# A change to a kernel

A Trainium2 kernel in raw Bass. Each change is traced through the code before it is run; then its result is given, and at the end why.

## The inputs

From the reference program:

~~~python
D_MODEL = 1024
BATCH = 1
SEQ = 256
DEPTH = 1
CHUNK = 64
RET_HEADS = 4
RET_HEAD_DIM = D_MODEL // 8
RET_WIDTH = RET_HEADS * RET_HEAD_DIM
POOL_WINDOWS = (2, 4, 8, 16)
POOL_GROUPS = len(POOL_WINDOWS)
POOL_GROUP_DIM = D_MODEL // 8
POOL_WIDTH = POOL_GROUPS * POOL_GROUP_DIM
MIX_WIDTH = RET_WIDTH + POOL_WIDTH
IN_WIDTH = 4 * RET_WIDTH + POOL_WIDTH
D_FF = ((8 * D_MODEL // 3 + 127) // 128) * 128
CONV_WIDTH = 3
ROPE_BASE = 10000.0
LN_EPS = 1e-5
RMS_EPS = 1e-6
DEEPNORM_ALPHA = (2.0 * DEPTH) ** 0.25
DEEPNORM_BETA = (8.0 * DEPTH) ** -0.25
Q_BLOCK = 128
HG_HEADS = 8
HG_DK = 128
HG_DV = D_MODEL // HG_HEADS
HG_KW = HG_HEADS * HG_DK
HG_VW = HG_HEADS * HG_DV
FOX_HEADS = 8
FOX_DH = 128
FOX_W = FOX_HEADS * FOX_DH
MEM_LEN = 256
MEM_HEADS = 4
MEM_DH = D_MODEL // MEM_HEADS
D_FF_2 = 2816
N_BRANCH = 2
EPS = 1e-6
IN_SPLITS = [HG_KW, HG_KW, HG_VW, HG_VW, FOX_W, FOX_W, FOX_W, FOX_HEADS, N_BRANCH * D_MODEL]
IN_COLS = sum(IN_SPLITS)
def setup_inputs(seed=0):
    out = dict(first_inputs(seed))
    for name, value in second_inputs(seed + 1).items():
        if name != "x":
            out[name + "_2"] = value
    return out
def setup_inputs(seed=0):
    import zlib
    import numpy as np
    out = dict(_drawn_inputs(seed))
    spreads = {}
    factors = {'conv_b': 8.0, 'b_gate_2': 8.0, 'ffn2_pre_g_2': 3.106, 'ffn2_post_g_2': 4.236}
    for name, (base, spread) in spreads.items():
        noise = np.random.default_rng([zlib.crc32(name.encode()), seed]).standard_normal(out[name].shape)
        drawn = base * np.exp(spread * noise) if base else spread * noise
        out[name] = __import__('jax').numpy.asarray(drawn.astype(out[name].dtype))
    for name, factor in factors.items():
        out[name] = (out[name] * factor).astype(out[name].dtype)
    return out
~~~

## The kernel

This version passes the check below. Parts that the changes do not touch are left out, as marked.

~~~python
from contextlib import ExitStack
import numpy as np
import concourse.bass as bass
from concourse import mybir
ALU = mybir.AluOpType
ACT = mybir.ActivationFunctionType
F32 = mybir.dt.float32
F32R = mybir.dt.float32r
BF16 = mybir.dt.bfloat16
U8 = mybir.dt.uint8
AX_X = mybir.AxisListType.X
P = 128
S = 256
TT = S // P
D = 1024
KC = D // P
NB = 512
RH = 4
# ... lines 19 to 21 left out
CHUNK = 64
WIDTHS = (2, 4, 8, 16)
HH = 8
HALF = HH // 2
# ... lines 26 to 29 left out
LEAD = 3
# ... lines 31 to 36 stand in the diff
NORMS = ("ret0", "ret1", "ret2", "ret3", "ln1", "ln2", "ffn1_pre", "ffn1_post", "mix_pre", "hg",
         "mem_kv", "mix_post", "mem_pre", "mem_post", "ffn2_pre", "ffn2_post")
# ... lines 39 to 42 left out
WIN2 = (("f", 1024), ("f", 1536), ("q", 0), ("q", 512), ("i", 2048), ("i", 2560),
# ... lines 44 to 46 left out
FROWS = 32 + HH
HG_STEPS = tuple((hf, lv) for hf in range(2) for lv in (0, *LEVELS, 128))
# ... lines 49 to 98 left out
    for tt in range(TT):
# ... lines 100 to 110 left out
        j, last = u // 2, u % 2 == 1
# ... lines 112 to 148 left out
PAIR = pair_plan()
AUX = aux_plan()
NS = {name: TT * n for n, name in enumerate(NORMS)}
NS["mix_half"] = NS["ret0"]
def build(nc, dram, out_dram):
    ctx = ExitStack()
    with ctx:
        nc_sem = {}
        def sem(name):
            if name not in nc_sem:
                nc_sem[name] = ctx.enter_context(nc.semaphore(name))
            return nc_sem[name]
# ... lines 161 to 163 left out
        def place(name, shape, dt, at):
            size = int(np.prod(shape[1:])) * {F32: 4, F32R: 4, BF16: 2, U8: 1}[dt]
            marks[name] = (at, at + size)
            assert base <= at and at + size <= top, (name, at, size, top)
            return nc.alloc_sbuf_tensor_at(name, shape, dt, offset=at)
        KB = 1024
# ... lines 170 to 176 left out
        gains = place("gains", [P, GSLOTS, D], F32, base + 128 * KB)
# ... lines 178 to 185 stand in the diff
            ("expsum", [P, HH, 2], F32), ("crossref", [P, HALF], F32)):
            small[name] = place(name, shape, dt, at)
            at = -(-marks[name][1] // 32) * 32
# ... lines 189 to 195 stand in the diff
        for name, shape, after in (("convw", [P, FC * 3], 0), ("convb", [P, FC], 288), ("pscale", [P, 4], 384),
                                   ("lbl", [P, 2, HH], 416), ("flb", [P, HH], 480), ("lb", [P, 4, HH], 512)):
# ... lines 198 to 204 left out
        conv = place("conv", [P, 2, 2, S], F32, area + 52 * KB)
# ... lines 206 to 225 left out
        pool_high = place("pool_high", [P, RH, S], F32R, area + 24 * KB)
# ... lines 227 to 238 stand in the diff
        stage = place("stage", [P, 2, TT, NB], F32, base + 104 * KB)
        fv = place("fv", [P, TT, D], F32, base + 104 * KB)
        ho = place("ho", [P, 2, TT, NB], F32, area)
        hg = place("hg", [P, TT, D], F32, area + 16 * KB)
        gate = [place("gate0", [P, TT, D], F32, area + 8 * KB),
                place("gate1", [P, TT, D], F32, area + 24 * KB)]
# ... lines 245 to 251 stand in the diff
        flog = place("flog", [P, TT, HH], F32, area + 62 * KB + 768)
        flabs = place("flabs", [P, TT, HH], F32, area + 62 * KB + 832)
        flmin = place("flmin", [P, TT, HH], F32, area + 62 * KB + 896)
        flogs = place("flogs", [P, TT, FROWS], F32, area + 63 * KB + 512)
        fcum = place("fcum", [FROWS, S], F32, area + 41 * KB)
        fones = place("fones", [FROWS, S], F32, area + 40 * KB)
# ... lines 258 to 286 left out
        mem_landed, out_stored, levels_landed = sem("mem_landed"), sem("out_stored"), sem("levels_landed")
        eps_ready = sem("eps_ready")
        roots_ready = sem("roots_ready")
        tile_done = sem("tile_done")
# ... lines 291 to 297 stand in the diff
        root_count = {key: n + 1 for n, key in enumerate(ROOT_ORDER)}
# ... lines 299 to 302 left out
        def x_at(name, tt, q=1):
            return x_count[name] - 2 * TT + 2 * tt + q + 1
        def normed_at(name, tt, q=1):
# ... lines 306 to 415 left out
        def _(pool):
# ... lines 417 to 424 left out
            by_head = lambda ap: ap.rearrange("p t (h d) -> p t h d", h=RH)
            def rotate(j, dst):
# ... lines 427 to 430 left out
                for tt in range(TT):
                    c4 = ropec[:, tt, :].unsqueeze(1).to_broadcast([P, RH, P])
                    pool.tensor_tensor(d4[:, tt], s4[:, tt], c4, ALU.mult).then_inc(rotated, 1)
                    for half in range(2):
                        o = slice(half * 64, half * 64 + 64)
                        i = slice(64 - half * 64, 128 - half * 64)
                        sn = ropes[:, tt, o].unsqueeze(1).to_broadcast([P, RH, 64])
                        pool.tensor_tensor(a4[:, tt, :, o], s4[:, tt, :, i], sn, ALU.mult).then_inc(rotated, 1)
# ... lines 439 to 445 stand in the diff
            pool.dma_start(small["flb"][:, :], dram["fox_f_bias_2"].partition_broadcast(P)).then_inc(consts2_landed, 16)
# ... lines 447 to 457 stand in the diff
                        .then_inc(mem_landed, 16)
# ... lines 459 to 461 left out
        def _(pe):
            done = [0]
            def unit(u, products, between=None):
                slot = u % SLOTS
                pe.wait_ge(unit_rest, u + 1)
                for n, (sh, sr, c, out, first, last) in enumerate(products):
# ... lines 468 to 472 left out
                    mm = pe.matmul(out, sr, wh, start=False, stop=last)
# ... lines 474 to 566 left out
            def aux(key):
                n, bank, used = AUX[key]
                assert n == done[0], (key, n, done[0])
                done[0] += 1
                if used:
                    pe.wait_ge(aux_taken[bank], used)
                return ps[:, bank, :]
# ... lines 574 to 763 left out
            def fox_logits(part):
# ... lines 765 to 768 left out
                for kc in range(4 * part, 4 * part + 4):
                    for tt in range(TT):
# ... lines 771 to 773 left out
                        mm = pe.matmul(o[:, 0:HH], xr, wf_parts[:, kc, 0:HH], start=False,
                                       stop=(kc == KC - 1 and tt == TT - 1), skip_group_check=True)
                if part:
                    mm.then_inc(aux_done, 1)
            def levels(n):
                hf, lv = HG_STEPS[n]
                pe.wait_ge(sem("level_ready"), n + 1)
                if lv == 0:
                    wait_taken(("qT", 2 * hf), ("qT", 2 * hf + 1))
# ... lines 783 to 807 stand in the diff
                for tt in range(TT):
                    out = aux(("hgo", hf, tt))
                    for h in range(HALF):
# ... lines 811 to 827 stand in the diff
                        mm = pe.matmul(o, fqT[:, n, tt * P:(tt + 1) * P], fkT[:, n, 0:w], start=False, stop=(tt == TT - 1))
                    mm.then_inc(aux_done, 1)
# ... lines 830 to 840 left out
            for u in range(36):
# ... lines 842 to 851 left out
                if u == 7:
                    out = aux(("flog", 1))
                    pe.wait_ge(sem("flog_ready"), 2)
                    for tt in range(TT):
                        mm = pe.transpose(out[0:FROWS, tt * P:(tt + 1) * P], flogs[:, tt, :], ident[:, :])
                    mm.then_inc(aux_done, 1)
# ... lines 858 to 867 stand in the diff
                    else:
# ... lines 869 to 873 left out
                for n in FOX_SLOT[u]:
                    if n == 0:
                        wait_taken(*((w + "T", g) for w in ("fq", "fk") for g in range(4)))
                        pe.wait_ge(sem("fcum_rest"), 2)
                        pe.wait_ge(consts1_landed, 16 * CONSTS1)
# ... lines 879 to 963 left out
        def _(act):
# ... lines 965 to 967 left out
            def step(ins):
                ins.then_inc(mine, 1)
                steps[0] += 1
            def settle():
                act.wait_ge(mine, steps[0])
# ... lines 973 to 990 left out
            def aux(key):
                n, bank, _ = AUX[key]
                act.wait_ge(aux_done, n + 1)
                return ps[:, bank, :]
            def group_to_high(key, dst):
# ... lines 996 to 998 left out
                act.activation(dst, src, ACT.Copy).then_inc(group_high, 1)
# ... lines 1000 to 1005 left out
            def take(key, dst, **how):
                _, bank, _ = AUX[key]
# ... lines 1008 to 1013 stand in the diff
                return pair_of[taken(name, j)[0]]
            def take_block(name, j, dst, func=ACT.Copy, **how):
                n, _ = taken(name, j)
                act.activation(dst, block_values(name, j), func, **how).then_inc(pair_taken[n], 1)
# ... lines 1018 to 1142 left out
                                   bias=small["convb"][:, f:f + 1]).then_inc(sem("conv_last"), 1)
# ... lines 1144 to 1215 left out
            def fox_log_sigmoids():
                act.wait_ge(aux_taken[AUX["flog", 0][1]], AUX["flog", 0][2] + 1)
                step(act.activation(flabs[:, :, :], flog[:, :, :], ACT.Abs))
                settle()
                act.activation(flabs[:, :, :], flabs[:, :, :], ACT.Exp, scale=-1.0).then_inc(sem("flog_exp"), 1)
                act.wait_ge(sem("flog_exp"), 1)
# ... lines 1222 to 1240 stand in the diff
                j, half = divmod(u, 2)
# ... lines 1242 to 1248 left out
                if u == 8:
                    act.wait_ge(sem("fcum_ready"), 1)
                    for c0, w in ((0, P), (P, S)):
                        act.activation(fbias[0:FROWS, c0:c0 + w], fcum[:, 0:w], ACT.Copy).then_inc(sem("fcum_high"), 1)
                if u == 5:
                    scaled("win2", j, stage[:, j % 2, :, :], ACT.Tanh, "mix_half", sem("q_tanh"))
                if half and j and WIN2[j - 1][0] in ("f", "q", "fq", "fk"):
# ... lines 1256 to 1265 stand in the diff
                        scaled("win2", j, stage[:, j % 2, :, :], ACT.Sigmoid)
# ... lines 1267 to 1269 left out
                    elif what == "g":
                        act.wait_ge(sem("level_exp"), len(HG_STEPS) - 2)
# ... lines 1272 to 1321 left out
                square_tile("mem_kv", tt, mem[:, tt, :], y[:, tt, :])
# ... lines 1323 to 1406 left out
        def _(vec):
# ... lines 1408 to 1410 left out
            def step(ins):
                ins.then_inc(mine, 1)
                steps[0] += 1
            def settle():
                vec.wait_ge(mine, steps[0])
# ... lines 1416 to 1434 left out
            def aux(key):
                n, bank, _ = AUX[key]
                vec.wait_ge(aux_done, n + 1)
                return ps[:, bank, :]
            def took(key, ins):
                ins.then_inc(aux_taken[AUX[key][1]], 1)
# ... lines 1441 to 1585 left out
            for tt in range(TT):
                at = (slice(None), slice(0, 4), slice(tt * P, (tt + 1) * P))
# ... lines 1588 to 1598 left out
            def conv_values(j):
                val, src = ((ps[:, UP1_BANKS[j] + g, :] if j >= TOKEN_UP1 else ps[:, 7 - g, :]).rearrange("p (c s) -> p c s", c=2)
                            for g in range(2))
# ... lines 1602 to 1610 stand in the diff
                            else:
# ... lines 1612 to 1619 left out
                ins = vec.tensor_tensor(conv[:, j % 2, :, :], convs[:, :, :], val, ALU.mult)
# ... lines 1621 to 1647 left out
            def ffn(u_name, d_name, h_name, pre, following):
# ... lines 1649 to 1658 left out
                def up_block(j):
                    split_to(UNIT[u_name] + 2 * j + 5)
                    values = block_values(u_name, j)[:, :, 256:NB]
                    for tt in range(TT):
                        silus[0] += 1
                        vec.wait_ge(sem("silu_done"), silus[0])
                        ins = vec.scalar_tensor_tensor(hid[:, j % 2, tt, :], values[:, tt, :], recips[:, c + tt:c + tt + 1],
# ... lines 1666 to 1682 left out
            lbl, lb = small["lbl"], small["lb"]
            vec.wait_ge(consts2_landed, 16 * CONSTS2)
            step(vec.tensor_tensor(lb[:, 2, :], lbl[:, 0, :], lbl[:, 1, :], ALU.max))
            settle()
            vec.tensor_tensor(lbl[:, :, :], lbl[:, :, :], lb[:, 2, :].unsqueeze(1).to_broadcast([P, 2, HH]),
                              ALU.subtract).then_inc(sem("lb_shifted"), 1)
# ... lines 1689 to 1692 left out
            settle()
# ... lines 1694 to 1701 stand in the diff
            post_norm("ffn1_post", 0.5, 0, "mix_pre")
# ... lines 1703 to 1714 left out
            def take_silu(j, d):
                for tt in range(TT):
# ... lines 1717 to 1771 stand in the diff
                    took(("lv", hf, 0, g), ins)
                settle()
                for g in range(2):
                    vec.wait_ge(aux_taken[AUX["lv", hf, 0, g][1]], AUX["lv", hf, 0, g][2] + 1)
            def fox_log_sigmoids():
# ... lines 1777 to 1782 left out
                for tt in range(TT):
                    ins = vec.scalar_tensor_tensor(flog[:, tt, :], z[:, tt, 1, :], factor[tt], flog[:, tt, :], ALU.mult, ALU.add)
# ... lines 1785 to 1787 left out
                vec.wait_ge(aux_taken[AUX["flog", 0][1]], AUX["flog", 0][2] + 1)
                step(vec.tensor_scalar(flmin[:, :, :], flog[:, :, :], 0.0, None, ALU.min))
                settle()
            for u in range(36):
                for n in HG_SLOT[u]:
                    hf, lv = HG_STEPS[n]
# ... lines 1794 to 1797 left out
                    elif n != 1:
# ... lines 1799 to 1806 stand in the diff
                        vec.tensor_tensor(flogs[:, :, c0:c0 + HH], flabs[:, :, :], flmin[:, :, :], ALU.subtract)\
                            .then_inc(sem("flog_ready"), 1)
# ... lines 1809 to 1815 stand in the diff
# ... lines 1816 to 1829 left out
                c = slice((j % 2) * NB, (j % 2 + 1) * NB)
# ... lines 1831 to 1838 stand in the diff
                        vec.wait_ge(sem("f_log"), k)
                    for g in range(2):
# ... lines 1841 to 1860 stand in the diff
                        vec.wait_ge(sem("level_ready"), n + 1)
                    place_scores(n)
                    if lv == 128:
# ... lines 1864 to 1870 stand in the diff
                        take_silu(j, stage[:, j % 2, :, :])
# ... lines 1872 to 1874 left out
                    elif what == "gate":
                        g = (j - 14) // 2
                        bias, values = gain(f"gate{g}")[:, c], block_values("win2", j)
                        for tt in range(TT):
                            ins = vec.scalar_tensor_tensor(gate[g][:, tt, c], values[:, tt, :], factor[tt], bias, ALU.mult, ALU.add)
                            if tt == 0:
                                step(ins)
                        took_block("win2", j, ins)
# ... lines 1883 to 1889 stand in the diff
                    for c0, w in ((0, P), (P, S)):
# ... lines 1891 to 2004 left out
# ... lines 2005 to 2022 stand in the diff
    full = np.where(seen, gamma[:, None, None] ** np.abs(i - j), 0.0) * P ** -0.5
# ... lines 2024 to 2045 left out
def kernel(**inputs):
    import concourse.bacc as _bacc
# ... lines 2048 to 2054 stand in the diff
    bias = np.asarray(inputs["b_gate_2"])[0]
# ... lines 2056 to 2063 left out
    arrays, dram = {}, {}
    for name, a in laid.items():
        a = np.ascontiguousarray(a)
        arrays[f"in_{name}_dram"] = a
        dram[name] = nc.dram_tensor(f"in_{name}_dram", a.shape, mybir.dt.from_np(a.dtype), kind="ExternalInput").ap()
# ... lines 2069 to 2072 stand in the diff
~~~

## The check

Each version is built for the chip and then run in the instruction-level simulator with its race detector on. The run must end, and the outputs must be finite and agree with the reference within bounds. A version can fail by a data race, a semaphore race, a deadlock, NaN or inf, wrong values, a read of memory that it has not written, or a refusal by the build. The simulator fills memory that was never written with NaN and refuses most reads of bytes that still belong to an earlier tile. The race detector takes semaphore waits and drains, with what follows from them, as order. Queue order serves between TensorE's matmuls and transposes, except in the row-tile case below; on another engine it does not order a compute instruction's write after an earlier compute instruction's read, whatever the distance. It also counts as data races, when nothing orders them, two engines on one PSUM bank and 32-partition quadrant, reads included; two matmuls from different row tiles of one tiling mode into one bank and quadrant; and two Pool instructions in which different Q7 cores both read or both write the same 16 partitions, the cores being counted from each operand's start partition. A wait on an engine's compute instruction covers its earlier compute instructions. Most reads of SBUF or PSUM bytes last written under another tensor's name are refused, padding included.

## Change 1, to the kernel above

~~~diff
--- before.py
+++ after.py
@@ -31,6 +31,18 @@
 WARM = (6, 4)
 GSLOTS = 3
 LEVELS = (1, 2, 4, 8, 16, 32, 64)
+MASK_AT = {0: 0}
+MASKS = P
+for _lv in LEVELS:
+    MASK_AT[_lv] = MASKS
+    MASKS += TT * HALF * (P // (2 * _lv))
+ORDER = np.concatenate([np.arange(P)[::-1], np.arange(P, S)])
+def grid(ap, at, *dims):
+    return bass.AP(ap.tensor, ap.offset + at, (tuple(ap.ap[0]),) + dims)
+def key_tokens(ap, width, lv):
+    return grid(ap, 0, (width + lv, TT), (2 * lv, HALF * P // (2 * lv)), (1, lv))
+def query_tokens(ap, width, lv):
+    return grid(ap, lv, (width - lv, TT), (2 * lv, HALF * P // (2 * lv)), (1, lv))
 NEG = -1e30
 GAINS = ("ln1_g", "ln1_b", "ln2_g", "ln2_b", "ffn1_post", "mix_pre", "hg_norm", "gate0",
          "gate1", "mem_kv", "mix_post", "mem_pre", "mem_post", "ffn2_post")
@@ -178,8 +190,8 @@
         at = base + 140 * KB
         small = {}
         for name, shape, dt in (
-            ("ident", [P, P], F32), ("identb", [P, P], BF16), ("causal", [P, P], BF16),
-            ("levelmask", [P, 8, P], U8), ("starts", [P, S], BF16),
+            ("ident", [P, P], F32), ("identb", [P, P], BF16), ("causal", [P, TT, P], BF16),
+            ("levelmask", [P, MASKS], U8),
             ("sums", [P, TT * len(NORMS)], F32), ("roots", [P, TT * len(NORMS)], F32),
             ("recips", [P, TT * len(NORMS)], F32), ("moments", [P, TT, 12], F32),
             ("meanvar", [P, TT, 2], F32), ("identr", [P, HH], F32R), ("eps", [P, 2 + 2 * TT], F32), ("negmax", [P, HH, 2], F32),
@@ -189,7 +201,7 @@
         identr = small["identr"]
         partsum = small["eps"][:, 2:2 + 2 * TT].rearrange("p (a t) -> p a t", a=2)
         ident, identb, causal = small["ident"], small["identb"], small["causal"]
-        levelmask, scanstart = small["levelmask"], small["starts"]
+        levelmask = small["levelmask"]
         sums, roots, recips = small["sums"], small["roots"], small["recips"]
         moments, meanvar, eps = small["moments"], small["meanvar"], small["eps"]
         area = -(-at // 256) * 256
@@ -227,12 +239,12 @@
         pool_rest = place("pool_rest", [P, RH, S], F32R, area + 28 * KB)
         rout = place("rout", [P, TT, NB], F32, area)
         rsq = place("rsq", [P, TT, NB], F32, area + 4 * KB)
-        hq = place("hq", [P, HH, S], F32, area)
-        hk = place("hk", [P, HH, S], F32, area + 8 * KB)
-        hb = place("hb", [P, HH, S], F32, area + 16 * KB)
-        he = place("he", [P, HALF, S], F32, area + 24 * KB)
-        hqk = place("hqk", [P, HALF, S], F32, area + 28 * KB)
-        ha = place("ha", [P, HALF, 384], F32, area + 32 * KB)
+        hq = place("hq", [P, 2, TT, HALF, P], F32, area)
+        hk = place("hk", [P, 2, TT, HALF, P], F32, area + 8 * KB)
+        hb = place("hb", [P, 2, TT, HALF, P], F32, area + 16 * KB)
+        he = place("he", [P, TT, HALF, P], F32, area + 24 * KB)
+        hqk = place("hqk", [P, 2, HALF * P], F32, area + 28 * KB)
+        ha = place("ha", [P, TT + 1, HALF, P], F32, area + 32 * KB)
         hi_ = place("hi", [P, TT, D], F32, area + 38 * KB)
         fqT = place("fqT", [P, HH, S], F32, area + 46 * KB)
         fkT = place("fkT", [P, HH, S], F32, area + 54 * KB)
@@ -245,7 +257,8 @@
         fp = place("fp", [P, 2, 384], F32, area + 32 * KB)
         fpT = place("fpT", [P, 2, 384], F32, area + 35 * KB)
         fo = place("fo", [P, HH, S], F32, area + 46 * KB)
-        levels32 = place("levels32", [P, 8, P], F32, area + 54 * KB)
+        levels32 = place("levels32", [P, MASKS], F32, area + 54 * KB)
+        scanstart = place("starts", [P, HALF * P], BF16, area + 59 * KB)
         wf_raw = place("wf_raw", [P, KC, HH], F32, area + 62 * KB)
         wf_parts = place("wf_parts", [P, KC, 2 * HH], F32R, area + 62 * KB + 256)
         wf_high, wf_rest = wf_parts[:, :, 0:HH], wf_parts[:, :, HH:2 * HH]
@@ -291,7 +304,7 @@
         x_ready = sem("x_ready")
         normed = sem("normed")
         rope_landed = sem("rope_landed")
-        CONSTS1, CONSTS2 = 9, 4
+        CONSTS1, CONSTS2 = 8, 4
         ROOT_ORDER = (("ret", 0),) + tuple((name, tt) for names in (
             ("ln1",), ("ln2",), ("ffn1_pre",), ("ffn1_post",), ("mix_pre",), ("hg",), ("mem_kv",), ("mix_post",), ("mem_pre",),
             ("mem_post",), ("ffn2_pre",), ("ffn2_post",)) for tt in range(TT) for name in names)
@@ -439,7 +452,7 @@
                 pool.wait_ge(rotated, 3 * TT * (j + 1))
                 pool.tensor_tensor(dst[:, :, :], dst[:, :, :], ra[:, :, :], ALU.add).then_inc(sem("rope_done"), 1)
             rotate(0, rq)
-            for name, src in (("wgain", "ffn_pre"), ("convw", "conv_w"), ("convb", "conv_b"), ("causal", "c_causal"), ("starts", "c_starts")):
+            for name, src in (("wgain", "ffn_pre"), ("convw", "conv_w"), ("convb", "conv_b"), ("causal", "c_causal")):
                 pool.dma_start(small[name][:], dram[src]).then_inc(consts1_landed, 16)
             rotate(1, rk)
             pool.dma_start(small["lbl"][:, :, :], dram["hg_lb_logits_2"]).then_inc(consts2_landed, 16)
@@ -447,11 +460,40 @@
             pool.dma_start(wf_raw[:, :, :], dram["w_in_2"].rearrange("(k p) n -> p k n", p=P)
                            [:, :, FLOGIT:FLOGIT + HH]).then_inc(consts2_landed, 16)
             pool.dma_start(identb[:, :], dram["c_identb"]).then_inc(consts2_landed, 16)
+            def diff(n):
+                hf, lv = HG_STEPS[n]
+                pool.wait_ge(sem("level_ready"), n)
+                if lv == 128:
+                    cr, b = small["crossref"], hb[:, hf, 1, :, :]
+                    pool.tensor_tensor(cr[:, :], b[:, :, CHUNK], b[:, :, 0], ALU.add).then_inc(sem("cross_sum"), 1)
+                    pool.wait_ge(sem("cross_sum"), hf + 1)
+                    last = lambda ap: ap.unsqueeze(2).to_broadcast([P, HALF, CHUNK])
+                    pool.tensor_tensor(he[:, 1, :, CHUNK:P], b[:, :, CHUNK:P], last(cr[:, :]), ALU.subtract)
+                    pool.tensor_tensor(he[:, 1, :, 0:CHUNK], b[:, :, 0:CHUNK], last(b[:, :, 0]), ALU.subtract)
+                    b = hb[:, hf, 0, :, :]
+                    ins = pool.tensor_tensor(he[:, 0, :, CHUNK:P], b[:, :, CHUNK:P], last(b[:, :, CHUNK - 1]), ALU.add)
+                else:
+                    e, b = he[:, :, :, :], hb[:, hf, :, :, :]
+                    blocks = HALF * P // (2 * lv)
+                    if lv == 64:
+                        ref = grid(b, lv - 1, (HALF * P + 1, TT), (2 * lv, blocks), (0, lv))
+                        ins = pool.tensor_tensor(key_tokens(e, HALF * P, lv), key_tokens(b, HALF * P, lv), ref, ALU.subtract)
+                    else:
+                        every = lambda ap, width: grid(ap, 0, (width, TT), (2 * lv, blocks), (1, 2 * lv))
+                        ref = grid(b, lv - 1, (HALF * P + 1, TT), (2 * lv, blocks), (0, 2 * lv))
+                        ins = pool.tensor_tensor(every(e, HALF * P), every(b, HALF * P), ref, ALU.subtract)
+                ins.then_inc(sem("level_diff"), 1)
             for n, name in enumerate(GAINS):
+                if name == "mem_kv":
+                    pool.wait_ge(sem("hb_ready"), 2)
+                    for k, (_, lv) in enumerate(HG_STEPS):
+                        if lv:
+                            diff(k)
                 if n >= GSLOTS:
                     pool.wait_ge(*gain_free(GAINS[n - GSLOTS]))
                 if name == "hg_norm":
-                    pool.dma_start(levels32[:, :, :], dram["c_levels"]).then_inc(levels_landed, 16)
+                    pool.dma_start(levels32[:, :], dram["c_levels"]).then_inc(levels_landed, 16)
+                    pool.dma_start(scanstart[:, :], dram["c_starts"]).then_inc(levels_landed, 16)
                 if name == "mem_kv":
                     pool.wait_ge(aux_done, AUX["fo", HH - 1][0] + 1)
                     pool.dma_start(mem[:, :, :], dram["mem_2"].rearrange("(t p) c -> p t c", p=P))\
@@ -783,25 +825,19 @@
                 if lv in LEVELS:
                     out = aux(("lv", hf, lv, 0))
                     for h in range(HALF):
-                        for tt in range(TT):
-                            t = slice(tt * P, (tt + 1) * P)
-                            q = hqk[:, h, t].rearrange("p (n s) -> p n s", s=2 * lv)[:, :, lv:2 * lv]
-                            c = (TT * h + tt) * P // 2
-                            keys = slice(tt * P, (tt + 1) * P - lv)
-                            mm = pe.matmul(out[0:P - lv, c:c + P // 2], hqk[:, h, keys], q, start=True, stop=True)
+                        mm = pe.matmul(grid(out, h * CHUNK, (S, TT), (1, CHUNK)), hqk[:, 0, h * P:(h + 1) * P],
+                                       grid(hqk[:, 1, :], h * CHUNK, (S, TT), (1, CHUNK)), start=True, stop=True)
                     mm.then_inc(aux_done, 1)
                     return
                 for g in range(1 if lv else 2):
                     out = aux(("lv", hf, lv, g))
                     for c in range(4):
                         o = out[:, c * P:(c + 1) * P]
-                        h, tt = (c, None) if lv == 128 else (2 * g + c // 2, c % 2)
-                        t = slice(0, P) if tt is None else slice(tt * P, (tt + 1) * P)
                         if lv == 0:
-                            mm = pe.matmul(o, hk[:, HALF * hf + h, t], hq[:, HALF * hf + h, t], start=True, stop=True)
+                            h, n = 2 * g + c // 2, c % 2
+                            mm = pe.matmul(o, hk[:, hf, n, h, :], hq[:, hf, n, h, :], start=True, stop=True)
                         else:
-                            mm = pe.matmul(o, hqk[:, h, t], hqk[:, h, P:S] if tt is None else hqk[:, h, t],
-                                           start=True, stop=True)
+                            mm = pe.matmul(o, hqk[:, 0, c * P:(c + 1) * P], hqk[:, 1, c * P:(c + 1) * P], start=True, stop=True)
                     mm.then_inc(aux_done, 1)
             def level_outputs(hf):
                 wait_taken(*(("lv", hf, v, g) for v in (0, *LEVELS, 128) for g in range(1 if v else 2)))
@@ -811,17 +847,17 @@
                         o = out[:, h * P:(h + 1) * P]
                         c = slice((HALF * hf + h) * P, (HALF * hf + h + 1) * P)
                         if tt == 0:
-                            mm = pe.matmul(o, ha[:, h, 0:P], hi_[:, 0, c], start=True, stop=True)
+                            mm = pe.matmul(o, ha[:, 1, h, :], hi_[:, 0, c], start=True, stop=True)
                         else:
-                            pe.matmul(o, ha[:, h, S:S + P], hi_[:, 0, c], start=True, stop=False)
-                            mm = pe.matmul(o, ha[:, h, P:S], hi_[:, 1, c], start=False, stop=True)
+                            pe.matmul(o, ha[:, 2, h, :], hi_[:, 0, c], start=True, stop=False)
+                            mm = pe.matmul(o, ha[:, 0, h, :], hi_[:, 1, c], start=False, stop=True)
                     mm.then_inc(aux_done, 1)
             def fox(n):
                 if n < HH:
                     out = aux(("fs", n))
                     pe.matmul(out[:, 0:P + S], identr[:, n:n + 1].to_broadcast([P, P]), fbias[:, :], start=True, stop=False)
                     diagonal = out[:, 0:P + S].rearrange("p (n c) -> p n c", n=3)[:, 0:3:2, :]
-                    pe.matmul(diagonal, identb[:, :], causal[:, :].unsqueeze(1).to_broadcast([P, 2, P]), start=False, stop=False)
+                    pe.matmul(diagonal, identb[:, :], causal[:, :, :], start=False, stop=False)
                     for tt in range(TT):
                         o = out[:, 0:P] if tt == 0 else out[:, P:P + S]
                         w = (tt + 1) * P
@@ -858,10 +894,11 @@
                 if u >= 2 and half == 1 and WIN2[j - 1][0] in ("f", "q", "fq", "fk"):
                     n, count = taken("win2", j - 1)
                     pe.wait_ge(pair_taken[n], count)
+                    tiles = (1, 0) if WIN2[j - 1][0] in ("f", "q") else (0, 1)
                     for g in range(2):
                         transposes((WIN2[j - 1][0] + "T", 2 * ((j - 1) % 2) + g),
                                    [stage[:, (j - 1) % 2, tt, c * P:(c + 1) * P]
-                                    for c in (2 * g, 2 * g + 1) for tt in range(TT)])
+                                    for c in (2 * g, 2 * g + 1) for tt in tiles])
                 for n in HG_SLOT[u]:
                     if n in last_levels:
                         level_outputs(HG_STEPS[n][0])
@@ -1008,6 +1045,8 @@
                 src = aux(key)[:, 0:int(np.prod(dst.shape[1:]))]
                 if len(dst.shape) == 3:
                     src = src.rearrange("p (k n) -> p k n", k=dst.shape[1])
+                if len(dst.shape) == 4:
+                    src = src.rearrange("p (k t n) -> p k t n", k=dst.shape[1], t=TT)
                 act.activation(dst, src, ACT.Copy, **how).then_inc(aux_taken[bank], 1)
             def block_values(name, j):
                 act.wait_ge(unit_used, filled(name, j))
@@ -1222,19 +1261,17 @@
                 act.activation(flabs[:, :, :], flabs[:, :, :], ACT.Ln, bias=1.0).then_inc(sem("flog_ln"), 1)
             def level_exp(n):
                 hf, lv = HG_STEPS[n]
-                hs = slice(HALF * hf, HALF * hf + HALF)
                 if lv == 0:
                     return
                 act.wait_ge(sem("level_diff"), n - hf)
                 if lv == 128:
-                    act.activation(he[:, :, 0:P], he[:, :, 0:P], ACT.Exp, scale=-1.0)
-                    act.activation(he[:, :, P:P + CHUNK], hb[:, hs, P:P + CHUNK], ACT.Exp)
-                    ins = act.activation(he[:, :, P + CHUNK:S], he[:, :, P + CHUNK:S], ACT.Exp)
+                    act.activation(he[:, 1, :, :], he[:, 1, :, :], ACT.Exp, scale=-1.0)
+                    act.activation(he[:, 0, :, 0:CHUNK], hb[:, hf, 0, :, 0:CHUNK], ACT.Exp)
+                    ins = act.activation(he[:, 0, :, CHUNK:P], he[:, 0, :, CHUNK:P], ACT.Exp)
                 else:
-                    e = he[:, :, :].rearrange("p h (n t) -> p (h n) t", t=2 * lv)
-                    b = hb[:, hs, :].rearrange("p h (n t) -> p (h n) t", t=2 * lv) if lv == 64 else e
-                    act.activation(e[:, :, 0:lv], e[:, :, 0:lv], ACT.Exp, scale=-1.0)
-                    ins = act.activation(e[:, :, lv:2 * lv], b[:, :, lv:2 * lv], ACT.Exp)
+                    keys, queries = key_tokens(he[:, :, :, :], HALF * P, lv), query_tokens(he[:, :, :, :], HALF * P, lv)
+                    act.activation(keys, keys, ACT.Exp, scale=-1.0)
+                    ins = act.activation(queries, query_tokens(hb[:, hf, :, :, :], HALF * P, lv) if lv == 64 else queries, ACT.Exp)
                 ins.then_inc(sem("level_exp"), 1)
             for u in range(36):
                 split_to(UNIT["win2"] + u + 5)
@@ -1256,10 +1293,13 @@
                     w, k = WIN2[j - 1][0], (j - 1) % 2
                     if w == "f":
                         act.wait_ge(sem("f_ready"), k + 1)
-                        act.activation(hb[:, HALF * k:HALF * k + HALF, :], he[:, :, :], ACT.Ln).then_inc(sem("f_log"), 1)
+                        act.activation(he[:, :, :, :], he[:, :, :, :], ACT.Ln).then_inc(sem("f_log"), 1)
                     else:
                         for g in range(2):
-                            dst = {"q": hq, "fq": fqT, "fk": fkT}[w][:, HALF * k + 2 * g:HALF * k + 2 * g + 2, :]
+                            if w == "q":
+                                dst = hq[:, k, :, 2 * g:2 * g + 2, :].rearrange("p t k n -> p k t n")
+                            else:
+                                dst = (fqT if w == "fq" else fkT)[:, HALF * k + 2 * g:HALF * k + 2 * g + 2, :]
                             take((w + "T", 2 * k + g), dst, scale={"q": 0.5, "fq": P ** -0.5, "fk": 1.0}[w])
                 if half:
                     if what == "f":
@@ -1602,9 +1642,13 @@
                 vec.wait_ge(sem("conv_last"), 2 * j + 2)
                 for tap, back in ((1, 1), (0, 2)):
                     for c in range(2):
-                        d = conv[:, j % 2, c, back:S]
-                        ins = vec.scalar_tensor_tensor(d, src[:, c, 0:S - back], small["convw"][:, 3 * (2 * j + c) + tap:3 * (2 * j + c) + tap + 1],
-                                                       d, ALU.mult, ALU.add)
+                        w = small["convw"][:, 3 * (2 * j + c) + tap:3 * (2 * j + c) + tap + 1]
+                        d, g = conv[:, j % 2, c, :], src[:, c, :]
+                        for m in range(back):
+                            first = d[:, P + m:P + m + 1]
+                            step(vec.scalar_tensor_tensor(first, g[:, back - 1 - m:back - m], w, first, ALU.mult, ALU.add))
+                        d = grid(d, 0, (P + back, TT), (1, P - back))
+                        ins = vec.scalar_tensor_tensor(d, grid(g, back, (P - back, TT), (1, P - back)), w, d, ALU.mult, ALU.add)
                         if (tap, c) == (0, 1):
                             if j < TOKEN_UP1:
                                 took(("convg", j), ins)
@@ -1694,8 +1738,8 @@
             for n in range(2):
                 step(vec.tensor_tensor(lb[:, n, :], lbl[:, n, :], lb[:, 3, :], ALU.mult))
             settle()
-            vec.wait_ge(levels_landed, 16)
-            step(vec.tensor_copy(levelmask[:, :, :], levels32[:, :, :]))
+            vec.wait_ge(levels_landed, 32)
+            step(vec.tensor_copy(levelmask[:, :], levels32[:, :]))
             settle()
             half_scaled("ffn1_post", 0.5, 0, 0)
             split_to(UNIT["win2"] + LEAD)
@@ -1717,55 +1761,41 @@
                     step(vec.tensor_scalar(d[:, tt, :], d[:, tt, :], 1.0, factor[tt], ALU.add, ALU.mult))
                 settle()
                 took_block("win2", j, vec.tensor_tensor(d, d, block_values("win2", j), ALU.mult))
-            def diff(n):
-                hf, lv = HG_STEPS[n]
-                b = hb[:, HALF * hf:HALF * hf + HALF, :]
-                vec.wait_ge(sem("level_ready"), n)
-                if lv == 128:
-                    cr = small["crossref"]
-                    step(vec.tensor_tensor(cr[:, :], b[:, :, CHUNK - 1], b[:, :, P - 1], ALU.add))
-                    settle()
-                    last = lambda ap: ap.unsqueeze(2).to_broadcast([P, HALF, CHUNK])
-                    vec.tensor_tensor(he[:, :, 0:CHUNK], b[:, :, 0:CHUNK], last(cr[:, :]), ALU.subtract)
-                    vec.tensor_tensor(he[:, :, CHUNK:P], b[:, :, CHUNK:P], last(b[:, :, P - 1]), ALU.subtract)
-                    ins = vec.tensor_tensor(he[:, :, P + CHUNK:S], b[:, :, P + CHUNK:S], last(b[:, :, P + CHUNK - 1]), ALU.add)
-                else:
-                    e = he[:, :, :].rearrange("p h (n t) -> p (h n) t", t=2 * lv)
-                    b = b.rearrange("p h (n t) -> p (h n) t", t=2 * lv)
-                    w = lv if lv == 64 else 2 * lv
-                    ref = b[:, :, lv - 1].unsqueeze(2).to_broadcast([P, HALF * S // (2 * lv), w])
-                    ins = vec.tensor_tensor(e[:, :, 0:w], b[:, :, 0:w], ref, ALU.subtract)
-                ins.then_inc(sem("level_diff"), 1)
             def apply_decays(n):
                 hf, lv = HG_STEPS[n]
-                hs = slice(HALF * hf, HALF * hf + HALF)
                 vec.wait_ge(sem("level_exp"), n - hf)
-                t = P if lv == 128 else lv
-                view = lambda ap: ap.rearrange("p h (n t) -> p (h n) t", t=2 * t)
-                e, o, q, k = view(he[:, :, :]), view(hqk[:, :, :]), view(hq[:, hs, :]), view(hk[:, hs, :])
-                step(vec.tensor_tensor(o[:, :, 0:t], e[:, :, 0:t], k[:, :, 0:t], ALU.mult))
-                settle()
-                vec.tensor_tensor(o[:, :, t:2 * t], e[:, :, t:2 * t], q[:, :, t:2 * t], ALU.mult)\
-                    .then_inc(sem("level_ready"), 1)
+                k_out, q_out = hqk[:, 0, :], hqk[:, 1, :]
+                if lv == 128:
+                    by_head = lambda ap: ap.rearrange("p (h t) -> p h t", h=HALF)
+                    step(vec.tensor_tensor(by_head(k_out), he[:, 1, :, :], hk[:, hf, 1, :, :], ALU.mult))
+                    settle()
+                    ins = vec.tensor_tensor(by_head(q_out), he[:, 0, :, :], hq[:, hf, 0, :, :], ALU.mult)
+                else:
+                    e, blocks = he[:, :, :, :], HALF * P // (2 * lv)
+                    step(vec.tensor_tensor(grid(k_out, 0, (lv, TT), (2 * lv, blocks), (1, lv)), key_tokens(e, HALF * P, lv),
+                                           key_tokens(hk[:, hf, :, :, :], HALF * P, lv), ALU.mult))
+                    settle()
+                    ins = vec.tensor_tensor(grid(q_out, 0, (S, TT), (lv, blocks), (1, lv)), query_tokens(e, HALF * P, lv),
+                                            query_tokens(hq[:, hf, :, :, :], HALF * P, lv), ALU.mult)
+                ins.then_inc(sem("level_ready"), 1)
             def place_scores(n):
                 hf, lv = HG_STEPS[n]
                 if lv == 128:
                     src = aux(("lv", hf, lv, 0)).rearrange("p (h t) -> p h t", h=HALF)
-                    took(("lv", hf, lv, 0), vec.tensor_copy(ha[:, :, S:S + P], src))
+                    took(("lv", hf, lv, 0), vec.tensor_copy(ha[:, 2, :, :], src))
                     return
-                m = levelmask[:, (0, *LEVELS).index(lv), :]
                 if lv:
-                    keys = P - lv
-                    view = lambda ap: ap.rearrange("p h (n s) -> p h n s", s=lv)
-                    d = ha[0:keys, :, 0:S].rearrange("p h (n s) -> p h n s", s=2 * lv)[:, :, :, lv:2 * lv]
-                    src = view(aux(("lv", hf, lv, 0))[0:keys].rearrange("p (h t) -> p h t", h=HALF))
-                    took(("lv", hf, lv, 0), vec.copy_predicated(d, view(m[0:keys].unsqueeze(1).to_broadcast([keys, HALF, P])), src))
+                    blocks = HALF * P // (2 * lv)
+                    mask = grid(levelmask[:, :], MASK_AT[lv], (blocks, TT), (1, blocks), (0, lv))
+                    src = grid(aux(("lv", hf, lv, 0)), 0, (S, TT), (lv, blocks), (1, lv))
+                    took(("lv", hf, lv, 0), vec.copy_predicated(query_tokens(ha[:, :, :, :], HALF * P, lv), mask, src))
                     vec.wait_ge(aux_taken[AUX["lv", hf, lv, 0][1]], AUX["lv", hf, lv, 0][2] + 1)
                     return
+                m = levelmask[:, 0:P]
                 for g in range(2):
                     src = aux(("lv", hf, 0, g)).rearrange("p (h t s) -> p h t s", h=2, t=TT)
                     for c in range(2):
-                        d = ha[:, 2 * g + c, 0:S].rearrange("p (t s) -> p t s", t=TT)
+                        d = ha[:, 0:TT, 2 * g + c, :]
                         ins = vec.copy_predicated(d, m.unsqueeze(1).to_broadcast([P, TT, P]), src[:, c])
                         if c == 0:
                             step(ins)
@@ -1799,8 +1829,6 @@
                         apply_decays(n)
                     if n == 0:
                         apply_decays(1)
-                    elif n + 1 < len(HG_STEPS) and HG_STEPS[n + 1][1]:
-                        diff(n + 1)
                 if u == 5:
                     vec.wait_ge(sem("flog_ln"), 1)
                     for c0 in (0, FROWS - HH):
@@ -1809,7 +1837,14 @@
                 if u == 7:
                     src = ps[0:FROWS, AUX["flog", 1][1], 0:S]
                     aux(("flog", 1))
-                    took(("flog", 1), vec.tensor_tensor_scan(fcum[:, :], fones[:, :], src, 0.0, ALU.mult, ALU.add))
+                    step(vec.tensor_tensor_scan(fcum[:, 0:P], fones[:, 0:P], src[:, 0:P], 0.0, ALU.mult, ALU.subtract))
+                    step(vec.tensor_tensor_scan(fcum[:, P:S], fones[:, P:S], src[:, P:S], 0.0, ALU.mult, ALU.add))
+                    settle()
+                    step(vec.tensor_copy(fones[:, 0:1], fcum[:, P - 1:P]))
+                    settle()
+                    step(vec.tensor_scalar(fcum[:, P:S], fcum[:, P:S], fones[:, 0:1], None, ALU.subtract))
+                    took(("flog", 1), vec.scalar_tensor_tensor(fcum[:, 0:P], fcum[:, 0:P], fones[:, 0:1], src[:, 0:P],
+                                                               ALU.subtract, ALU.add))
                     vec.wait_ge(aux_taken[AUX["flog", 1][1]], AUX["flog", 1][2] + 1)
                     step(vec.memset(fbias[:, :].bitcast(F32), 0.0))
                     settle()
@@ -1831,8 +1866,6 @@
                 if u == 5:
                     vec.wait_ge(sem("q_tanh"), 1)
                     take_silu(j, stage[:, j % 2, :, :])
-                if u == 7:
-                    diff(1)
                 if half and j and WIN2[j - 1][0] == "f":
                     k = (j - 1) % 2
                     if k:
@@ -1841,20 +1874,33 @@
                         src = aux(("fT", 2 * k + g))
                         for c in range(2):
                             h = HALF * k + 2 * g + c
-                            ins = vec.tensor_scalar(he[:, 2 * g + c, :], src[:, c * S:(c + 1) * S], lb[:, 1, h:h + 1],
-                                                    lb[:, 0, h:h + 1], ALU.mult, ALU.add)
+                            ins = vec.tensor_scalar(he[:, :, 2 * g + c, :], src[:, c * S:(c + 1) * S].rearrange("p (t n) -> p t n", t=TT),
+                                                    lb[:, 1, h:h + 1], lb[:, 0, h:h + 1], ALU.mult, ALU.add)
                             if c == 0:
                                 step(ins)
                         took(("fT", 2 * k + g), ins)
                     settle()
                     for g in range(2):
                         vec.wait_ge(aux_taken[AUX["fT", 2 * k + g][1]], AUX["fT", 2 * k + g][2] + 1)
-                    vec.tensor_scalar(hk[:, HALF * k:HALF * k + HALF, :], he[:, :, :], -1.0, 1.0, ALU.mult, ALU.add)\
+                    vec.tensor_scalar(hk[:, k, :, :, :], he[:, :, :, :], -1.0, 1.0, ALU.mult, ALU.add)\
                         .then_inc(sem("f_ready"), 1)
                     vec.wait_ge(sem("f_log"), k + 1)
-                    for h in range(HALF * k, HALF * k + HALF):
-                        step(vec.tensor_tensor_scan(hb[:, h, :], scanstart[:, :], hb[:, h, :], 0.0, ALU.mult, ALU.add))
+                    rows = TT * HALF
+                    by_chunk = lambda ap: ap.rearrange("p h (c t) -> p (h c) t", t=CHUNK)
+                    flat = lambda ap: ap.rearrange("p h t -> p (h t)")
+                    last = HALF * P - 1
+                    step(vec.tensor_tensor_scan(flat(hb[:, k, 0, :, :]), scanstart[:, :], flat(he[:, 0, :, :]), 0.0, ALU.mult, ALU.add))
+                    b, l, total = by_chunk(hb[:, k, 1, :, :]), by_chunk(he[:, 1, :, :]), hqk[:, 0, 0:rows]
+                    step(vec.tensor_tensor_scan(flat(hb[:, k, 1, :, :])[:, 1:last + 1], scanstart[:, 0:last], flat(he[:, 1, :, :])[:, 0:last],
+                                                0.0, ALU.mult, ALU.subtract))
                     settle()
+                    step(vec.tensor_tensor(total, l[:, :, CHUNK - 1], b[:, :, CHUNK - 1], ALU.subtract))
+                    settle()
+                    step(vec.tensor_copy(b[:, :, 0], total))
+                    settle()
+                    vec.tensor_tensor(b[:, :, 1:CHUNK], b[:, :, 1:CHUNK], total.unsqueeze(2).to_broadcast([P, rows, CHUNK - 1]), ALU.add)\
+                        .then_inc(sem("hb_ready"), 1)
+                    vec.wait_ge(sem("hb_ready"), k + 1)
                 for n in HG_SLOT[u]:
                     hf, lv = HG_STEPS[n]
                     if lv == 0:
@@ -1864,7 +1910,7 @@
                         for tt in range(TT):
                             took(("hgo", hf, tt), vec.tensor_copy(ho[:, hf, tt, :], aux(("hgo", hf, tt))))
                         if hf == 0:
-                            vec.memset(ha[:, :, :], 0.0).then_inc(sem("level_ready"), 1)
+                            vec.memset(ha[:, :, :, :], 0.0).then_inc(sem("level_ready"), 1)
                 if half:
                     if what == "q" and u != 5:
                         vec.wait_ge(sem("q_tanh"), j % 2 + 1)
@@ -1883,7 +1929,7 @@
                 if u == 3:
                     fox_log_sigmoids()
                 if u == 5:
-                    vec.memset(ha[:, :, :], 0.0).then_inc(sem("level_ready"), 1)
+                    vec.memset(ha[:, :, :, :], 0.0).then_inc(sem("level_ready"), 1)
                 if u == 8:
                     vec.wait_ge(sem("fcum_high"), 2)
                     r = slice(FROWS - HH, FROWS)
@@ -2005,18 +2051,19 @@
             assert split[0] == UNIT["end"]
 def constants():
     f32 = np.float32
-    tok = np.arange(S)
+    tok = ORDER
     out = {"c_ident": np.eye(P, dtype=f32), "c_identb": np.eye(P, dtype=f32).astype(np.dtype("bfloat16"))}
-    causal = np.where(np.arange(P)[None, :] <= np.arange(P)[:, None], 0.0, NEG).astype(f32)
-    out["c_causal"] = causal.astype(np.dtype("bfloat16"))
-    starts = np.broadcast_to((tok % CHUNK != 0).astype(f32), (P, S))
+    at = tok.reshape(TT, P)
+    causal = np.where(at[None, :, :] <= at.T[:, :, None], 0.0, NEG).astype(f32)
+    out["c_causal"] = np.ascontiguousarray(causal).astype(np.dtype("bfloat16"))
+    starts = np.broadcast_to((np.arange(HALF * P) % CHUNK != 0).astype(f32), (P, HALF * P))
     out["c_starts"] = np.ascontiguousarray(starts).astype(np.dtype("bfloat16"))
     s, t = np.arange(P)[:, None], np.arange(P)[None, :]
     levels = [s == t]
     for n in LEVELS:
-        pairs = (s // (2 * n) == t // (2 * n)) & (s % (2 * n) < n)
-        levels.append(np.tile(pairs[:, t[0] % (2 * n) >= n], (1, TT)))
-    out["c_levels"] = np.ascontiguousarray(np.stack(levels, 1).astype(f32))
+        own = s // (2 * n) == np.arange(P // (2 * n))[None, :]
+        levels += [np.tile(own & (s % (2 * n) < n), (1, HALF)), np.tile(own & (s % (2 * n) >= n), (1, HALF))]
+    out["c_levels"] = np.ascontiguousarray(np.concatenate(levels, 1).astype(f32))
     gamma = 1.0 - 2.0 ** (-5.0 - np.arange(RH))
     i, j = tok[None, :], tok[:, None]
     seen = (i // CHUNK >= j // CHUNK)
@@ -2048,7 +2095,7 @@
     from concourse.bass_utils import run_bass_kernel_spmd as _run
     nc = _bacc.Bacc("TRN2", target_bir_lowering=False, num_devices=1)
     laid = {name: np.asarray(inputs[name])[0] for name in _WEIGHTS}
-    laid["x"] = np.asarray(inputs["x"])[0]
+    laid["x"] = np.asarray(inputs["x"])[0][ORDER]
     laid["mem_2"] = np.asarray(inputs["mem_2"])[0]
     for name, src in _VECTORS.items():
         laid["gain_" + name] = np.asarray(inputs[src])[0]
@@ -2069,4 +2116,4 @@
     out = nc.dram_tensor("out_0_dram", (S, D), F32, kind="ExternalOutput").ap()
     build(nc, dram, out)
     r = _run(nc, [arrays], core_ids=[0])
-    return r.results[0]["out_0_dram"].reshape(1, S, D)
+    return r.results[0]["out_0_dram"].reshape(1, S, D)[:, ORDER]
~~~

### Trace

1. The hunks in order.
 - Constants: `MASK_AT`, `MASKS`, `ORDER`, and access-pattern builders `grid`, `key_tokens`, `query_tokens`.
 - Small buffers: `causal` becomes [P,2,P], `levelmask` [P,MASKS], `starts` leaves.
 - Area buffers: `hq/hk/hb/he/ha` get tile-major layouts and `hqk` one part for keys and one for queries; `levels32` grows; `starts` sits at 59 KB; CONSTS1 goes 9 to 8.
 - Pool: the `starts` DMA moves to `levels_landed`; `diff(n)` arrives from Vector, with `cross_sum`, `level_diff`.
 - PE: `levels`, `level_outputs`, fox causal, transpose tile order.
 - Act: `take`, `level_exp`, Ln into `he`, q destination.
 - Vector: convolution taps, mask wait 32, `apply_decays`, `place_scores`, `fcum`, `hb` scans, `hb_ready`.
 - Host: constants and permuted x and output.

2. Space. MASKS = 128 + 8*(64+32+16+8+4+2+1) = 1144. `levels32` takes 4576 B from 54 KB and ends below 59 KB. `starts` takes 512*2 = 1 KB there. The small group changes by +256 +120 -512, so it shrinks. `he` is 4 KB, `hqk` 4 KB, `ha` 6 KB, the others 8 KB, as before.

3. Does `starts` collide with `fkT` (54 to 62 KB)? Its last read is the scan at u=5. Act waits `fcum_ready` at u=8, set by Vector after that, and the fk blocks come later in the order. Vector waits `levels_landed` 32, both DMAs in full, so the shared semaphore is met only at its total. Earlier users of 58 to 60 KB stand in left-out lines; no printed line shows a conflict.

4. Token order. Tile 0 holds tokens 127..0, tile 1 holds 128..255. `tiles = (1, 0)` for f and q puts tile 1 at index 0 and the reversed tile at index 1. ORDER is its own inverse, so `[:, ORDER]` on the output restores tokens.

5. `hb` index 1. The scan writes positions 1..511 with `out[i+1] = start[i]*out[i] - l[i]`. Position 63 holds minus the sum of l[0..62]; `total = l[63] - b[63]` is the chunk sum. `tensor_copy(b[:, :, 0], total)` fills all eight chunk heads, position 0 included, so nothing stays unwritten. Adding total gives the suffix sum from t, which is the cumulative sum in token order. Each dependent step has `settle()`, and the last is waited by `hb_ready`. `he` is reused by k=1 after these waits; `hqk` as scratch is read under the same cover.

6. `diff` on Pool. Operands are SBUF F32. For lv=1, ref sits at 0 in index 0 and at 512+1 in index 1, the last key token of each block. For lv=64 it is 63 and 576, the chunk totals. For lv=128, `cr = b[64] + b[0]` sums both reversed chunks. Could a Q7 core read stale `cr`? The Trainium skill's GPSIMD page says consecutive Pool instructions are no barrier; `pool.wait_ge(sem("cross_sum"), hf + 1)` closes it.

7. Counts. `level_ready` is 1 after the u=5 memset, 2..9 after `apply_decays(1..8)`, 10 after the second memset, 11 after step 10. `diff(1)` waits 1, `diff(8)` 8, `diff(10)` 10, `diff(17)` 17. `level_diff` reaches 8 then 16; Act waits n-hf: 1, 8, 9 at n=10, 16 at n=17. Does Pool's queue cycle? The diffs precede `mem_kv`, whose gain waits for `hg_norm`; gate0 and gate1 wait on ffn1_post and mix_pre, used before. The mem DMA already waited for fox. No cycle shows.

8. Removed Vector waits. `diff` waited `level_ready`, ordering successive `hqk` writes. Now `apply_decays(n)` waits `level_exp`, whose Act instruction waits `level_diff`, whose Pool instruction waited `level_ready >= n`. The order is kept, and it also frees `he` before Pool overwrites it.

9. Scores at lv=1. `k_out` interleaves tile keys at 2b and 2b+1, which are their real positions. `q_out` is tile*256 + block. PE head h takes keys h*128..h*128+127 and writes columns h*64 and 256+h*64, each 64 wide: over four heads all 512 columns of the bank. The mask rows are `s%2n<n` for index 0 and `>=n` for index 1, each tiled over four heads: 256 blocks, matching `(blocks, TT)`. The destination starts at lv for index 0 and 512 for index 1. At lv=64 there are 4 blocks, queries at 64..127 and 512..575. All agree. lv=0 rebinds `n` in `levels` only after its last use as step number.

10. `level_outputs`: ha[1] with hi_[0], ha[2] (cross) with hi_[0], ha[0] with hi_[1]. These match index against tile. The `ha` memset is waited by `level_ready` before scores are placed.

11. Convolution, back=2. Tile 0 takes d[0..125] from g[2..127]; tile 1 takes d[130..255] from g[128..253]. The firsts are d[128] from g[1] (token 126) and d[129] from g[0] (token 127). Right at the token boundary. The firsts and the main instruction touch disjoint elements; a wait on the later main instruction covers them. The lines after a tap are partly left out.

12. `fcum`. The first scan gives c = minus the prefix; `fones[0]` becomes -total after a settle. Tile 1 subtracts it, adding total. Tile 0 becomes c + total + l, the suffix sum. The only PSUM input in the last instruction is `src`, satisfying the one-PSUM-input rule in the Trainium skill's PSUM page. `hi` overlaps `fones`, and Act's `fcum_ready` wait comes first.

13. `causal` is [P,TT,P] with key token at most query token; blocks 0 and 2 of the fox bank are the diagonals of tiles 0 and 1. CONSTS1 loses exactly the moved DMA. The retention mask uses `tok`, now ORDER; the rope and pooling constants are left out.

14. Weighing. The riskiest new access is Pool writing `he` while Vector and Act use it; `pool.wait_ge(sem("level_ready"), n)` closes it. The unseen remnants are the constants and the 58 to 60 KB range. No printed line fails, so the forecast is a pass.

Verdict before the run: it passes the check (chance of passing: 80 in 100).

### Result

The version passed the check. It also gave the right result on a Trainium2 chip.

## Why change 1 passed

A near version read memory that it had not written, or went out of bounds:

~~~text
RuntimeError: Attempt to read data for sbuf tensor hq_108 (id: 65) accessed memory that's potentially conflicting with
  - ho_119 (line 180, 
~~~

From that version to this one (the hunks that bear on the fault; 6 others are left out):

~~~diff
--- before.py
+++ after.py
@@ -240,7 +240,7 @@
         rout = place("rout", [P, TT, NB], F32, area)
         rsq = place("rsq", [P, TT, NB], F32, area + 4 * KB)
-        hq = place("hq", [P, TT, HH, P], F32, area)
-        hk = place("hk", [P, TT, HH, P], F32, area + 8 * KB)
-        hb = place("hb", [P, TT, HH, P], F32, area + 16 * KB)
+        hq = place("hq", [P, 2, TT, HALF, P], F32, area)
+        hk = place("hk", [P, 2, TT, HALF, P], F32, area + 8 * KB)
+        hb = place("hb", [P, 2, TT, HALF, P], F32, area + 16 * KB)
         he = place("he", [P, TT, HALF, P], F32, area + 24 * KB)
         hqk = place("hqk", [P, 2, HALF * P], F32, area + 28 * KB)
@@ -836,6 +835,6 @@
                         o = out[:, c * P:(c + 1) * P]
                         if lv == 0:
-                            h, n = HALF * hf + 2 * g + c // 2, c % 2
-                            mm = pe.matmul(o, hk[:, n, h, :], hq[:, n, h, :], start=True, stop=True)
+                            h, n = 2 * g + c // 2, c % 2
+                            mm = pe.matmul(o, hk[:, hf, n, h, :], hq[:, hf, n, h, :], start=True, stop=True)
                         else:
                             mm = pe.matmul(o, hqk[:, 0, c * P:(c + 1) * P], hqk[:, 1, c * P:(c + 1) * P], start=True, stop=True)
@@ -1299,6 +1297,8 @@
                     else:
                         for g in range(2):
-                            hs = slice(HALF * k + 2 * g, HALF * k + 2 * g + 2)
-                            dst = hq[:, :, hs, :].rearrange("p t k n -> p k t n") if w == "q" else (fqT if w == "fq" else fkT)[:, hs, :]
+                            if w == "q":
+                                dst = hq[:, k, :, 2 * g:2 * g + 2, :].rearrange("p t k n -> p k t n")
+                            else:
+                                dst = (fqT if w == "fq" else fkT)[:, HALF * k + 2 * g:HALF * k + 2 * g + 2, :]
                             take((w + "T", 2 * k + g), dst, scale={"q": 0.5, "fq": P ** -0.5, "fk": 1.0}[w])
                 if half:
@@ -1764,19 +1764,18 @@
             def apply_decays(n):
                 hf, lv = HG_STEPS[n]
-                hs = slice(HALF * hf, HALF * hf + HALF)
                 vec.wait_ge(sem("level_exp"), n - hf)
                 k_out, q_out = hqk[:, 0, :], hqk[:, 1, :]
                 if lv == 128:
                     by_head = lambda ap: ap.rearrange("p (h t) -> p h t", h=HALF)
-                    step(vec.tensor_tensor(by_head(k_out), he[:, 1, :, :], hk[:, 1, hs, :], ALU.mult))
+                    step(vec.tensor_tensor(by_head(k_out), he[:, 1, :, :], hk[:, hf, 1, :, :], ALU.mult))
                     settle()
-                    ins = vec.tensor_tensor(by_head(q_out), he[:, 0, :, :], hq[:, 0, hs, :], ALU.mult)
+                    ins = vec.tensor_tensor(by_head(q_out), he[:, 0, :, :], hq[:, hf, 0, :, :], ALU.mult)
                 else:
                     e, blocks = he[:, :, :, :], HALF * P // (2 * lv)
                     step(vec.tensor_tensor(grid(k_out, 0, (lv, TT), (2 * lv, blocks), (1, lv)), key_tokens(e, HALF * P, lv),
-                                           key_tokens(hk[:, :, hs, :], HH * P, lv), ALU.mult))
+                                           key_tokens(hk[:, hf, :, :, :], HALF * P, lv), ALU.mult))
                     settle()
                     ins = vec.tensor_tensor(grid(q_out, 0, (S, TT), (lv, blocks), (1, lv)), query_tokens(e, HALF * P, lv),
-                                            query_tokens(hq[:, :, hs, :], HH * P, lv), ALU.mult)
+                                            query_tokens(hq[:, hf, :, :, :], HALF * P, lv), ALU.mult)
                 ins.then_inc(sem("level_ready"), 1)
             def place_scores(n):
~~~

The easiest place to break was memory shared under two names. `hq` and `ho` are both placed at `area`: `hq` is 8 KB per partition, and `ho` is `[P, 2, TT, NB]` F32, 4 KB per half. When half 0 ends, Vector copies its outputs into `ho[:, hf, tt, :]` with hf = 0, filling bytes 0 to 4 KB. Half 1 of the levels still has to read its queries.

`hq = place("hq", [P, 2, TT, HALF, P], F32, area)` puts the half outermost. Half 0's queries fill 0 to 4 KB and half 1's 4 to 8 KB, so `ho[:, 0]` lands only on queries whose readers have finished. The original `[P, HH, S]` protected them in the same way: heads 0 to 3 filled the first 4 KB.

The near version had `[P, TT, HH, P]`. There half 1's queries in index 0 lay at 2 to 4 KB, under `ho[:, 0]`. Its message names a read of `hq` conflicting with `ho`, and does not name the instruction. Likely it is a half 1 read: the level 0 matmul or `apply_decays`.

The deciding rule is the check's: most reads of bytes last written under another name are refused, as this one was. On a chip such a read would likely take output values as queries (not run).

The trace in hindsight. The forecast was right, but the trace never reached the place the near version shows: it checked sizes in step 2 and never set `ho` against the half order of `hq`. Steps 4 to 11, on order, counts and indices, carried the pass. Step 3 (the order of `fk` blocks and where `fcum_ready` is raised), step 7 (gains "used before") and step 12 (the same wait) rested on left-out lines. The result settles, for the simulator's check, the 58 to 60 KB range, the left-out constants and the Pool queue; the chip run also gave the right result.

To carry over. When a change reorders the dimensions of a buffer that shares bytes with a later one, compute the byte range of each part still to be read at every write through the other name; an unchanged total size is not enough.
